# A change to a kernel

A Trainium2 kernel in raw Bass. Each change is traced through the code before it is run; then its result is given, and at the end why.

## The inputs

From the reference program:

~~~python
D_MODEL = 1024
BATCH = 1
SEQ = 512
DEPTH = 2
DEC_BATCH = 8
DEC_SEQ = 8
PAST_LEN = 2048
PAGE_SIZE = 128
N_MIXERS = 2
N_ATTN_LAYERS = (DEPTH + N_MIXERS - 1) // N_MIXERS
N_REC_LAYERS = DEPTH // N_MIXERS
N_HEADS = 16
QK_NOPE = 64
QK_ROPE = 32
V_HEAD = 64
Q_LORA = 512
KV_LORA = 256
ROPE_THETA = 10000.0
SOFTMAX_SCALE = (QK_NOPE + QK_ROPE) ** -0.5
Q_BLOCK = 128
LRU_WIDTH = D_MODEL
N_LRU_BLOCKS = 8
LRU_BLOCK = LRU_WIDTH // N_LRU_BLOCKS
LRU_C = 8.0
REC_CONV_W = 4
D_FF = 3 * D_MODEL
FFN_CONV_W = 3
EPS = 1e-6
kernel_name = "hybrid_mla_rglru_convffn_step"
~~~

The reference program's inputs, by name, type and shape:

~~~text
x_prompt: float32 [1, 512, 1024]
x_sample: float32 [8, 8, 1024]
cache_ckv: float32 [1, 160, 128, 256]
cache_krope: float32 [1, 160, 128, 32]
page_table: int32 [8, 16]
state_lru_h: float32 [1, 8, 1024]
state_lru_conv: float32 [1, 8, 3, 1024]
state_ffn_conv: float32 [2, 8, 2, 3072]
norm_mix: float32 [2, 1024]
norm_ffn: float32 [2, 1024]
attn_w_down: float32 [1, 1024, 800]
attn_g_q_lora: float32 [1, 512]
attn_w_uq: float32 [1, 512, 1536]
attn_g_kv_lora: float32 [1, 256]
attn_g_qn: float32 [1, 64]
attn_g_qr: float32 [1, 32]
attn_g_kn: float32 [1, 64]
attn_g_kr: float32 [1, 32]
attn_w_uk: float32 [1, 256, 16, 64]
attn_w_uv: float32 [1, 256, 16, 64]
attn_w_o: float32 [1, 1024, 1024]
rec_w_in: float32 [1, 1024, 2048]
rec_conv_w: float32 [1, 4, 1024]
rec_conv_b: float32 [1, 1024]
rec_w_a: float32 [1, 8, 128, 128]
rec_b_a: float32 [1, 8, 128]
rec_w_i: float32 [1, 8, 128, 128]
rec_b_i: float32 [1, 8, 128]
rec_lambda: float32 [1, 1024]
rec_w_out: float32 [1, 1024, 1024]
ffn_w_up: float32 [2, 1024, 6144]
ffn_conv_w: float32 [2, 3, 3072]
ffn_conv_b: float32 [2, 3072]
ffn_w_down: float32 [2, 3072, 1024]
~~~

## The kernel

This version passes the check below. Parts that the changes do not touch are left out, as marked.

~~~python
from contextlib import ExitStack
import concourse.bass as bass
from concourse import mybir
F32 = mybir.dt.float32
F32R = mybir.dt.float32r
I32 = mybir.dt.int32
BF16 = mybir.dt.bfloat16
ALU = mybir.AluOpType
ACT = mybir.ActivationFunctionType
AX = mybir.AxisListType
P = 128
D = 1024
# ... lines 13 to 18 left out
QL, KL = 512, 256
HQ = NH * TS
PAGES, PAGE = 16, 128
# ... lines 22 to 44 left out
A_UK, A_CKV, A_OT, A_V, A_QC, A_P = 0, 5120, 8576, 13184, XN, AP_
# ... lines 46 to 50 left out
def build(nc, I, O):
    with ExitStack() as ctx:
# ... lines 53 to 67 left out
        cnat = sb("cnat", [TN, KL + 1])
# ... lines 69 to 114 left out
        def load_tile(sp, t, src, it=0):
# ... lines 116 to 257 left out
        def keep_inputs(dve):
# ... lines 259 to 275 left out
            dve.memset(cnat[:, KL:KL + 1], 1.0)
# ... lines 277 to 283 left out
        onat = area(A_OT + 2304, 5, KL + DR)
# ... lines 285 to 289 left out
        def down_src(t):
            n0 = min(t * P, QL + KL + DR - P)
# ... lines 292 to 301 left out
        def down_pe(pe):
# ... lines 303 to 319 left out
            for i in range(5):
# ... lines 321 to 325 left out
                pe.transpose(ps[0:n, i % 2, KL:KL + DR], krw_rope[:, i * P:i * P + n],
                             ident[0:DR, 0:DR]).then_inc(on_ps, 1)
        def down_act(act):
# ... lines 329 to 341 left out
            inverse_root(act, two(rs[2]), pair(2), KL, d_ln, d_rs, 2)
# ... lines 343 to 347 left out
        def down_dve(dve, ch):
# ... lines 349 to 381 left out
            for i in range(5):
                n = P if i < 4 else TN
                dve.wait_ge(on_ps, i + 1)
                dve.tensor_copy(onat[0:n, i, :], ps[0:n, i % 2, 0:KL + DR]).then_inc(on_ev, 1)
            dve.wait_ge(on_ev, 5)
            dve.tensor_copy(cnat[:, 0:KL], onat[0:TN, 4, 0:KL]).then_inc(on_ev, 1)
        def down_store(sp):
            sp.wait_ge(on_ev, 5)
            sp.dma_start(O["ckv_prompt"][0, 0].rearrange("(i p) c -> p i c", p=P), onat[:, 0:4, 0:KL]).then_inc(s_onat, 16)
            sp.dma_start(O["krope_prompt"][0, 0].rearrange("(i p) c -> p i c", p=P), onat[:, 0:4, KL:KL + DR])\
              .then_inc(s_onat, 16)
            sp.dma_start(O["ckv_sample"][0].rearrange("b t c -> (b t) c"), onat[0:TN, 4, 0:KL]).then_inc(s_onat, 16)
            sp.dma_start(O["krope_sample"][0].rearrange("b t c -> (b t) c"), onat[0:TN, 4, KL:KL + DR])\
# ... lines 395 to 513 left out
        wukT = area(A_P, NH, KL)
# ... lines 515 to 517 left out
        wt_ps, wt_ev, qs_ok, qa_ps, qa_hi, qa_lo = (sem("wt_ps"), sem("wt_ev"), sem("qs_ok"), sem("qa_ps"),
                                                    sem("qa_hi"), sem("qa_lo"))
# ... lines 520 to 523 left out
        def values_pe(pe):
# ... lines 525 to 528 left out
            for h in range(NH):
# ... lines 530 to 532 left out
                for k in range(2):
                    mm = pe.transpose(ps[0:DN, b, (h % 2) * KL + k * P:(h % 2) * KL + (k + 1) * P],
# ... lines 535 to 607 left out
        p_s, p_max, p_exp, p_inv, p_ok, p_t, p_tev, p_o, p_oev, p_n, p_nev = (
            sem("p_s"), sem("p_max"), sem("p_exp"), sem("p_inv"), sem("p_ok"), sem("p_t"), sem("p_tev"),
            sem("p_o"), sem("p_oev"), sem("p_n"), sem("p_nev"))
# ... lines 611 to 633 left out
        def key_norm(dve, j):
            dve.wait_ge(k_rs, j + 1)
            if j >= 2:
                dve.wait_ge(p_n, 2 * (j - 1))
# ... lines 638 to 653 left out
        def new_scores(pe, h):
            if h == 8:
                pe.wait_ge(p_nev, 1)
            pe.matmul(ps[0:TN, 7, (h % 8) * TN:(h % 8 + 1) * TN], kcat[0:96, h % 4, TP:T], qc[0:96, h, TP:T],
                      start=True, stop=True).then_inc(p_n, 1)
# ... lines 659 to 675 left out
        LAG = 3
        def prompt_pe(pe):
            pe.wait_ge(res_l, 2)
            pe.wait_ge(k_rope, 1)
            pe.wait_ge(m_ok, 1)
            pe.wait_ge(qa_lo, 4)
            pe.wait_ge(wt_ev, 16)
            key_pair(pe, 0)
            key_sum(pe, 0)
            for u in range(UNITS + LAG):
                if u < UNITS:
                    h, qb = divmod(u, 4)
                    scores(pe, u)
                    if qb == 3:
                        new_scores(pe, h)
                    if u % 8 == 0 and h // 2 < 7:
                        key_pair(pe, h // 2 + 1)
                    if u % 8 == 4 and h // 2 < 7:
                        key_sum(pe, h // 2 + 1)
                if u >= LAG:
                    probs_turn(pe, u - LAG)
                    if (u - LAG) % 4 == 3 and u - LAG >= 7:
                        attend(pe, (u - LAG) // 4 - 1)
            attend(pe, NH - 1)
        def prompt_act(act):
            key_square(act, 0)
            key_root(act, 0)
            for u in range(UNITS + LAG):
                if u < UNITS:
                    h, qb = divmod(u, 4)
                    n = (qb + 1) * P
                    act.wait_ge(p_max, u + 1)
                    if u >= 4:
                        act.wait_ge(p_t, u - 3)
                    act.activation(pr[u % 4][:, 0:n], ps[:, u % 2, 0:n], ACT.Exp, bias=cols[:, u % 4:u % 4 + 1],
                                   accum_out=cols[:, 4 + u % 4:5 + u % 4]).then_inc(p_exp, 1)
                    if u % 8 == 2 and h // 2 < 7:
                        key_square(act, h // 2 + 1)
                    if u % 8 == 5 and h // 2 < 7:
                        key_root(act, h // 2 + 1)
                if u >= LAG:
                    v = u - LAG
                    h, qb = divmod(v, 4)
                    act.wait_ge(p_t, v + 1)
                    if qb == 0 and h >= 2:
                        act.wait_ge(p_o, h - 1)
                    act.copy(pT[:, h % 2, 0:qb + 1, qb * P:(qb + 1) * P],
                             ps[:, 2 + v % 2, 0:(qb + 1) * P].rearrange("p (k q) -> p k q", q=P)).then_inc(p_tev, 1)
        def prompt_dve(dve):
            dve.wait_ge(res_l, 4)
            dve.wait_ge(wt_ps, 16)
            dve.wait_ge(s_onat, 64)
            for k in range(4):
                ins = dve.tensor_copy(kcat[DN:DN + DR, k, :], krw_rope[:, :])
            ins.then_inc(k_rope, 1)
            key_evacuate(dve, 0)
            key_norm(dve, 0)
            for u in range(UNITS + 1):
                if u < UNITS:
                    h, qb = divmod(u, 4)
                    n = (qb + 1) * P
                    dve.wait_ge(p_s, u + 1)
                    if u >= 4:
                        dve.wait_ge(p_exp, u - 3)
                    dve.tensor_reduce(cols[:, u % 4:u % 4 + 1], ps[:, u % 2, 0:n], AX.X, ALU.max, negate=True)\
                       .then_inc(p_max, 1)
                if u >= 1:
                    v = u - 1
                    m = (v % 4 + 1) * P
                    dve.wait_ge(p_exp, v + 1)
                    dve.reciprocal(cols[:, 8 + v % 4:9 + v % 4], cols[:, 4 + v % 4:5 + v % 4]).then_inc(p_inv, 1)
                    dve.wait_ge(p_inv, v + 1)
                    dve.tensor_scalar(pr[v % 4][:, 0:m], pr[v % 4][:, 0:m], cols[:, 8 + v % 4:9 + v % 4], None,
                                      ALU.mult).then_inc(p_ok, 1)
                if u < UNITS:
                    if u % 8 == 1 and h // 2 < 7:
                        key_evacuate(dve, h // 2 + 1)
                    if u % 8 == 6 and h // 2 < 7:
                        key_norm(dve, h // 2 + 1)
                    if u % 8 == 7 and u >= 15:
# ... lines 756 to 761 stand in the diff
            dve.tensor_copy(oT[:, j, 0:TP], ps[:, 6, :]).then_inc(p_oev, 1)
        def new_block(dve, g):
            dve.wait_ge(p_n, 8 * g + 8)
            for b in range(NB):
                ins = dve.tensor_tensor(snew[0:TN, b, g * 64:(g + 1) * 64].rearrange("p (h t) -> p h t", h=8),
                                        ps[0:TN, 7, :].rearrange("p (h b t) -> p b h t", h=8, b=NB)[:, b],
                                        nmask[:, b * TS:(b + 1) * TS].unsqueeze(1).to_broadcast([TN, 8, TS]), ALU.add)
            ins.then_inc(p_nev, 1)
        cpg = area(A_QC, 2 * PAGES, 260)
        s_all = [area(A_P + i * SEQ_BLOCKS * HQ, SEQ_BLOCKS, HQ) for i in range(2)]
        a_sb = [area(A_P + 2 * SEQ_BLOCKS * HQ + i * 512, 4, HQ) for i in range(2)]
        sqk = area(A_P + 2 * SEQ_BLOCKS * HQ + 1024, 2, 1024)
        ctxT = area(A_CKV, 2, NH, TN)
        ct_hi = area(A_CKV + 2048, 2, 2, P, dt=F32R)
        ct_lo = area(A_CKV + 2560, 2, 2, P, dt=F32R)
        krp = sb("krp", [P, 4, DR])
        krT = sb("krT", [P, 2, P])
        qr_s = sb("qr_s", [P, 2, HQ])
        ssq = sb("ssq", [P, 2, 4 * NH])
        cx = area(A_V, KL)
        mx = area(A_V + 256, P)
        dg = area(A_V + 384, P)
        pg_in = [sem(f"pg_in{i}") for i in range(4)]
        t_ps, t_hi, t_lo, kb_mm, kb_sq, a_ev, b_mm, sq_ok, g_red = (
            sem("t_ps"), sem("t_hi"), sem("t_lo"), sem("kb_mm"), sem("kb_sq"), sem("a_ev"), sem("b_mm"),
            sem("sq_ok"), sem("g_red"))
        g_ln, g_rs, g_s1, g_s = sem("g_ln"), sem("g_rs"), sem("g_s1"), sem("g_s")
        q_hi, q_lo, q_r, n_ok = sem("q_hi"), sem("q_lo"), sem("q_r"), sem("n_ok")
        x_max, x_mt, x_m, x_dg, x_mb, x_sub, x_exp, x_ctx, x_inv, x_cx, x_ct, x_cev = (
            sem("x_max"), sem("x_mt"), sem("x_m"), sem("x_dg"), sem("x_mb"), sem("x_sub"), sem("x_exp"),
            sem("x_ctx"), sem("x_inv"), sem("x_cx"), sem("x_ct"), sem("x_cev"))
        s_init = sem("s_init")
        def page_load(sp, b, par, i, free):
            page = sp.value_load(pt[0:1, bass.ds(b * PAGES + i, 1)], min_val=0, max_val=I["cache_ckv"].shape[1] - 1)
            src = I["cache_ckv"][0][bass.ds(page, 1), :, :].rearrange("a p c -> p (a c)")
            if free and i < 3:
                sp.wait_ge(x_ctx, b - 1)
            elif free or i >= 4 or par:
                sp.wait_ge(t_ps, b * PAGES + i - 3)
            sp.dma_start(cpg[:, par * PAGES + i, 0:KL], src).then_inc(pg_in[i % 4], 16)
            src = I["cache_krope"][0][bass.ds(page, 1), :, :].rearrange("a p c -> p (a c)")
            sp.dma_start(krp[:, i % 4, :], src).then_inc(pg_in[i % 4], 16)
        def turn(pe, b, par, i):
            pe.wait_ge(pg_in[i % 4], 32 * (b * 4 + i // 4 + 1))
            if i >= 2 or par or not isinstance(b, int):
                pe.wait_ge(t_lo, b * PAGES + i - 1)
            bank = 3 + i % 2
            for k in range(2):
                pe.transpose(ps[:, bank, k * P:(k + 1) * P], cpg[:, par * PAGES + i, k * P:(k + 1) * P], ident)
            pe.transpose(ps[0:DR, bank, 2 * P:3 * P], krp[:, i % 4, :], ident).then_inc(t_ps, 1)
        def page_products(pe, b, par, i):
            pe.wait_ge(t_lo, b * PAGES + i + 1)
            later = i >= 1 or par or not isinstance(b, int)
            if i == 0:
                pe.wait_ge(q_lo, b + 1)
            c0 = [0, 384, 768 if par else 896]
            for j in range(3):
                if later:
                    pe.wait_ge(kb_sq, 3 * (b * PAGES + i) - 2 + j)
                    if j == 2:
                        pe.wait_ge(a_ev, b * PAGES + i)
                col = slice(c0[j], c0[j] + 384)
                for k in range(2):
                    pe.matmul(ps[:, j, 0:384], ct_hi[:, i % 2, k, :], uk[:, 0, k, col], start=(k == 0), stop=False)
                    pe.matmul(ps[:, j, 0:384], ct_hi[:, i % 2, k, :], uk[:, 1, k, col], start=False, stop=False)
                    mm = pe.matmul(ps[:, j, 0:384], ct_lo[:, i % 2, k, :], uk[:, 0, k, col], start=False,
                                   stop=(k == 1))
                mm.then_inc(kb_mm, 1)
            g = i // 4
            if i % 4 == 0 and (g >= 2 or par or not isinstance(b, int)):
                pe.wait_ge(g_s, b * 4 + g - 1)
            pe.matmul(ps[:, 5 + g % 2, (i % 4) * HQ:(i % 4 + 1) * HQ], krT[DN:DN + DR, i % 2, :],
                      qr_s[DN:DN + DR, par, :], start=True, stop=True).then_inc(b_mm, 1)
        def tail_pe(pe, b, par, i):
            if i == 3:
                pe.wait_ge(x_max, b + 1)
                pe.wait_ge(x_cev, b + 1)
                pe.transpose(ps[:, 7, 0:P], mx, ident).then_inc(x_mt, 1)
            if i == 5:
                pe.wait_ge(x_dg, b + 1)
                pe.matmul(ps[:, 7, P:2 * P], ones, dg, start=True, stop=True).then_inc(x_mb, 1)
            if 9 <= i <= 13:
                if i == 9:
                    pe.wait_ge(x_exp, b + 1)
                for k in range(4 * (i - 9), min(4 * (i - 9) + 4, SEQ_BLOCKS)):
                    n = P if k < PAGES else TN
                    rhs = cpg[:, par * PAGES + k, 0:KL + 1] if k < PAGES else cnat[:, :]
                    mm = pe.matmul(ps[:, 7, 0:KL + 1], s_all[par][0:n, k, :], rhs, start=(k == 0),
                                   stop=(k == SEQ_BLOCKS - 1))
                if i == 13:
                    mm.then_inc(x_ctx, 1)
            if i == 15:
                pe.wait_ge(x_cx, b + 1)
                for k in range(2):
                    mm = pe.transpose(ps[:, 7, k * P:(k + 1) * P], cx[:, k * P:(k + 1) * P], ident)
                mm.then_inc(x_ct, 1)
        def seq_pe(pe, b, par, tail, last):
            for i in range(PAGES):
                if i < PAGES - 1:
                    turn(pe, b, par, i + 1)
                elif not last:
                    turn(pe, b + 1, 1 - par, 0)
                page_products(pe, b, par, i)
                if tail:
                    tail_pe(pe, b - 1, 1 - par, i)
        def hi_act(act, b, par, i):
            act.wait_ge(t_ps, b * PAGES + i + 1)
            if i >= 2 or par or not isinstance(b, int):
                act.wait_ge(kb_mm, 3 * (b * PAGES + i - 1))
            act.copy(ct_hi[:, i % 2, :, :].rearrange("p a b -> p (a b)"), ps[:, 3 + i % 2, 0:KL]).then_inc(t_hi, 1)
        def group_act(act, b, g):
            act.wait_ge(sq_ok, b * PAGES + 4 * g + 4)
            v = ssq[:, g % 2, :]
            act.activation(v, v, ACT.Ln, bias=EPS, scale=1.0 / DN).then_inc(g_ln, 1)
            act.wait_ge(g_ln, b * 4 + g + 1)
            act.activation(v, v, ACT.Exp, scale=-0.5).then_inc(g_rs, 1)
        def query_act(act, b, par, first):
            if not first:
                act.wait_ge(kb_mm, 3 * PAGES * (b - 1))
            c0 = 768 if par else 1152
            act.copy(uk[:, 0, :, c0:c0 + P], f32(qabs[0][:, :, bass.ds(b, 1), :]).rearrange("p k a q -> p k (a q)"))\
               .then_inc(q_hi, 1)
        def query_dve(dve, b, par, first):
            if not first:
                dve.wait_ge(kb_mm, 3 * PAGES * (b - 1))
                dve.wait_ge(b_mm, PAGES * (b - 1))
                dve.wait_ge(x_ctx, b - 1)
            c0 = 768 if par else 1152
            dve.tensor_copy(uk[:, 1, :, c0:c0 + P], f32(qabs[1][:, :, bass.ds(b, 1), :]).rearrange("p k a q -> p k (a q)"))
            dve.tensor_copy(qr_s[DN:DN + DR, par, :], snew[DN:DN + DR, bass.ds(b, 1), :].rearrange("p a q -> p (a q)"))
            dve.tensor_copy(s_all[par][0:TN, PAGES, :], snew[0:TN, bass.ds(b, 1), :].rearrange("p a q -> p (a q)"))\
               .then_inc(q_lo, 1)
        def seq_act(act, b, par, tail, last):
            for i in range(PAGES):
                if i == 8 and not last:
                    query_act(act, b + 1, 1 - par, isinstance(b, int) and b == 0)
                if i < PAGES - 1:
                    hi_act(act, b, par, i + 1)
                elif not last:
                    hi_act(act, b + 1, 1 - par, 0)
                for j in range(3):
                    act.wait_ge(kb_mm, 3 * (b * PAGES + i) + j + 1)
                    if j == 0 and (i >= 2 or par or not isinstance(b, int)):
                        act.wait_ge(sq_ok, b * PAGES + i - 1)
                    if j < 2:
                        dst, src = sqk[:, i % 2, j * 384:(j + 1) * 384], ps[:, j, 0:384]
                    else:
                        dst, src = sqk[:, i % 2, 768:1024], ps[:, 2, P * par:P * par + 256]
                    act.activation(dst, src, ACT.Square).then_inc(kb_sq, 1)
                if i % 4 == 0 and (i or par or not isinstance(b, int)):
                    group_act(act, b if i else b - 1, i // 4 - 1 if i else 3)
                if tail and i == 7:
                    act.wait_ge(x_sub, b)
                    act.activation(s_all[1 - par].rearrange("p a b -> p (a b)"),
                                   s_all[1 - par].rearrange("p a b -> p (a b)"), ACT.Exp).then_inc(x_exp, 1)
        def lo_dve(dve, b, par, i):
            dve.wait_ge(t_hi, b * PAGES + i + 1)
            if i >= 2 or par or not isinstance(b, int):
                dve.wait_ge(b_mm, b * PAGES + i - 1)
            dve.tensor_copy(krT[DN:DN + DR, i % 2, :], ps[0:DR, 3 + i % 2, 2 * P:3 * P])
            dve.tensor_tensor(ct_lo[:, i % 2, :, :].rearrange("p a b -> p (a b)"), ps[:, 3 + i % 2, 0:KL],
                              f32(ct_hi[:, i % 2, :, :]).rearrange("p a b -> p (a b)"), ALU.subtract).then_inc(t_lo, 1)
        def group_dve(dve, b, par, g):
            n = b * 4 + g
            dve.wait_ge(g_rs, n + 1)
            dve.wait_ge(a_ev, b * PAGES + 4 * g + 4)
            dst = s_all[par][:, 4 * g:4 * g + 4, :].rearrange("p a (h t) -> p (a h) t", t=TS)
            dve.tensor_tensor(dst, a_sb[g % 2].rearrange("p a (h t) -> p (a h) t", t=TS),
                              ssq[:, g % 2, :].unsqueeze(2).to_broadcast([P, 4 * NH, TS]), ALU.mult).then_inc(g_s1, 1)
            dve.wait_ge(g_s1, n + 1)
            dve.wait_ge(b_mm, b * PAGES + 4 * g + 4)
            flat = s_all[par][:, 4 * g:4 * g + 4, :].rearrange("p a q -> p (a q)")
            dve.tensor_tensor(flat, flat, ps[:, 5 + g % 2, :], ALU.add).then_inc(g_s, 1)
        def tail_dve(dve, b, par, i):
            if i == 2:
                dve.wait_ge(g_s, 4 * b + 4)
                dve.wait_ge(q_lo, b + 1)
                dve.tensor_reduce(mx, s_all[par].rearrange("p k q -> p q k"), AX.X, ALU.max).then_inc(x_max, 1)
            if i == 4:
                dve.wait_ge(x_mt, b + 1)
                dve.tensor_reduce(cols[:, 12:13], ps[:, 7, 0:P], AX.X, ALU.max).then_inc(x_m, 1)
                dve.wait_ge(x_m, b + 1)
                dve.tensor_scalar(dg, ident, cols[:, 12:13], None, ALU.mult).then_inc(x_dg, 1)
            if i == 6:
                dve.wait_ge(x_mb, b + 1)
                dve.tensor_tensor(s_all[par], s_all[par],
                                  ps[:, 7, P:2 * P].unsqueeze(1).to_broadcast([P, SEQ_BLOCKS, HQ]), ALU.subtract)\
                   .then_inc(x_sub, 1)
            if i == 14:
                dve.wait_ge(x_ctx, b + 1)
                dve.reciprocal(cols[:, 13:14], ps[:, 7, KL:KL + 1]).then_inc(x_inv, 1)
                dve.wait_ge(x_inv, b + 1)
                dve.tensor_scalar(cx, ps[:, 7, 0:KL], cols[:, 13:14], None, ALU.mult).then_inc(x_cx, 1)
            if i == 15:
                dve.wait_ge(x_ct, b + 1)
                for k in range(2):
                    ins = dve.tensor_copy(ctxT[:, k, :, bass.ds(b * TS, TS)],
                                          ps[:, 7, k * P:(k + 1) * P].rearrange("p (h t) -> p h t", t=TS))
                ins.then_inc(x_cev, 1)
        def seq_dve(dve, b, par, tail, last):
            for i in range(PAGES):
                if i < PAGES - 1:
                    lo_dve(dve, b, par, i + 1)
                elif not last:
                    lo_dve(dve, b + 1, 1 - par, 0)
                n = b * PAGES + i
                q0 = 0 if par else 256
                dve.wait_ge(kb_sq, 3 * n + 3)
                dve.tensor_copy(a_sb[(i // 4) % 2][:, i % 4, :], ps[:, 2, q0:q0 + HQ]).then_inc(a_ev, 1)
                dve.tensor_reduce(ssq[:, (i // 4) % 2, (i % 4) * NH:(i % 4 + 1) * NH],
                                  sqk[:, i % 2, :].rearrange("p (h e) -> p h e", e=DN), AX.X, ALU.add)\
                   .then_inc(sq_ok, 1)
                if i % 4 == 1 and (i > 1 or par or not isinstance(b, int)):
                    if i == 1:
                        group_dve(dve, b - 1, 1 - par, 3)
                    else:
                        group_dve(dve, b, par, i // 4 - 1)
                if tail:
                    tail_dve(dve, b - 1, 1 - par, i)
                if i == 14 and not last:
# ... lines 982 to 991 stand in the diff
                seq_pe(pe, r * 2 + 2, 0, True, False)
            seq_pe(pe, LAST, 1, True, True)
            for i in range(PAGES):
                tail_pe(pe, LAST, 1, i)
            pe.wait_ge(s_uv, 32)
            pe.wait_ge(x_cev, NB + 1)
            for h in range(NH):
                r = slice(DV * (h % 2), DV * (h % 2) + DV)
                for k in range(2):
                    mm = pe.matmul(ps[r, 0, (h // 2) * TN:(h // 2 + 1) * TN], uv2[:, k, h * DV:(h + 1) * DV],
                                   ctxT[:, k, h, :], start=(k == 0), stop=(k == 1))
            mm.then_inc(o_mm, 1)
        uv2 = area(A_UK, 2, D)
# ... lines 1005 to 1013 stand in the diff
                seq_act(act, r * 2 + 2, 0, True, False)
            seq_act(act, LAST, 1, True, True)
            group_act(act, LAST, 3)
            act.wait_ge(x_sub, NB)
            act.activation(s_all[1].rearrange("p a b -> p (a b)"), s_all[1].rearrange("p a b -> p (a b)"),
                           ACT.Exp).then_inc(x_exp, 1)
            split_hi(act, WO0)
            act.wait_ge(x_cev, NB + 1)
            for c in range(DC):
                if c == 0:
                    act.wait_ge(o_ev, 1)
                act.copy(o_hi[:, c, :], oT[:, c, :]).then_inc(d_hi, 1)
# ... lines 1026 to 1036 stand in the diff
                seq_dve(dve, r * 2 + 2, 0, True, False)
            seq_dve(dve, LAST, 1, True, True)
            group_dve(dve, LAST, 1, 3)
            for i in range(PAGES):
                tail_dve(dve, LAST, 1, i)
            dve.wait_ge(o_mm, 1)
            dve.tensor_copy(oT[:, :, TP:T], ps[:, 0, :].rearrange("p (c t) -> p c t", c=DC)).then_inc(o_ev, 1)
            for c in range(DC):
                dve.wait_ge(d_hi, c + 7)
                if c >= DC - 2:
                    dve.wait_ge(d_lo, c + 1)
# ... lines 1048 to 1055 stand in the diff
                for par in range(2):
                    for i in range(PAGES):
                        page_load(sp, r * 2 + 2 + par, par, i, True)
            sp.wait_ge(kb_mm, 3 * PAGES * NB)
            sp.dma_start(uv2, I["attn_w_uv"][0].rearrange("(k p) h d -> p k (h d)", p=P)).then_inc(s_uv, 16)
        def proj_src(name):
            w = I[name][0].rearrange("(k p) n -> p k n", p=P)
            return lambda d: w[:, :, d * P:(d + 1) * P]
        def proj_act(act, t0, i, split):
            for d in range(DC):
                if t0 + d + 1 > split:
                    split_hi(act, t0 + d + 1)
                x_added(act, t0 + d)
                norm_chunk_act(act, i, d)
        def proj_dve(dve, t0, i):
            for d in range(DC):
                add_x(dve, t0 + d, d)
                x_added(dve, t0 + d)
                norm_chunk_dve(dve, i, d)
        def proj_pool(pool, t0, i):
            for d in range(DC):
                split_lo(pool, t0 + d + 1)
                norm_add(pool, i, d)
        def attention_out_pe(pe):
            for d in range(DC):
                tile_product(pe, WO0 + d, WO0 + d + 6, o_hi, o_lo,
                             ready=(lambda k: pe.wait_ge(d_lo, k + 7)) if d == 0 else None).then_inc(w_used, 1)
        def rec_out_pe(pe):
            for part in (range(DC - 1), range(DC - 1, DC)):
                for d in range(2):
                    mm = tile_product(pe, OUT0 + d, OUT0 + d + 6, h_hi, h_lo, part=part,
                                      ready=(lambda k: pe.wait_ge(r_yl, k + 1)) if d == 0 else None)
                    if part[0]:
                        mm.then_inc(w_used, 1)
            states_pe(pe)
            for d in range(2, DC):
                tile_product(pe, OUT0 + d, OUT0 + d + 6, h_hi, h_lo).then_inc(w_used, 1)
        fnat = area(AP_, FF)
        frow = area(AP_, FF)
        FT = (FW - 1) * (1 + NB)
        ftail = snew[:].rearrange("p a b -> p (a b)")[:, 0:2 * FC * FT].rearrange("p (f t) -> p f t", f=FC)
        GB = TP + FW - 1
        gb = area(R1, 2, GB + NB * (FW - 1 + TS))
        CBN = GB + NB * (FW - 1 + TS) - (FW - 1)
        cb = area(R1 + 2 * 594, 2, CBN + FW - 1)
        hf = area(R1 + 4 * 594, 2, T)
        fpar = sb("fpar", [P, FC, F_ALL])
        SG = FW - 1 + TS
        S = {k: sem(f"f_{k}") for k in ("nat", "par", "parev", "conv", "silu", "h", "ch", "tail", "tailev", "store")}
        def gate_out(dve, pr_, buf, pad, w):
            dve.tensor_tensor(buf[:, pad:pad + HT], ps[:, 2 * pr_, 0:HT], rs[0][:, 0:HT], ALU.mult)
            dve.tensor_tensor(buf[:, pad + HT:pad + TP], ps[:, 2 * pr_ + 1, 0:TP - HT], rs[0][:, HT:TP], ALU.mult)
            dst = buf[:, TP + pad:TP + pad + NB * w].rearrange("p (b t) -> p b t", t=w)[:, :, pad:pad + TS]
            return dve.tensor_tensor(dst, ps[:, 2 * pr_ + 1, TP - HT:HT].rearrange("p (b t) -> p b t", t=TS),
                                     rs[0][:, TP:T].rearrange("p (b t) -> p b t", t=TS), ALU.mult)
        def ffn_load(sp, l, t0):
            for row, src in ((F_ST, I["state_ffn_conv"][l].rearrange("b w d -> (b w) d")),
                             (F_CW, I["ffn_conv_w"][l]), (F_CB, I["ffn_conv_b"][l:l + 1, :])):
                sp.dma_start(fnat[row:row + src.shape[0], :], src).then_inc(S["nat"], 16)
            up = I["ffn_w_up"][l].rearrange("(k p) n -> p k n", p=P)
            dn = I["ffn_w_down"][l].rearrange("(s k p) n -> s p k n", p=P, k=TF)
            with sp.Fori(0, THIRDS) as s:
                with sp.Fori(0, 4) as r:
                    for j in range(4):
                        col = (s * TF + r * 2 + j // 2) * P + (j % 2) * FF
                        load_tile(sp, t0 + j, up[:, :, bass.ds(col, P)], s * 6 + r)
                with sp.Fori(0, 2) as r:
                    for j in range(4):
                        src = dn[bass.ds(s, 1), :, :, bass.ds(r * 512 + j * P, P)]
                        load_tile(sp, t0 + 16 + j, src.rearrange("a p k n -> p (a k) n"), s * 6 + r)
        def ffn_pe(pe, l, t0, i):
            def up(s, r, first):
                for j in range(2):
                    t = t0 + 2 * j
                    it = s * 6 + r
                    tile_product(pe, t, t + 6, xn_hi, xn_lo, it,
                                 ready=norm_ready(pe, i) if first and j == 0 else None).then_inc(w_used, 1)
                    if first and j == 0:
                        norm_sum(pe, i)
                        pe.wait_ge(S["nat"], 48 * l + 48)
# ... lines 1136 to 1647 left out
_OUTS = [("y_prompt", (1, TP, D)), ("y_sample", (NB, TS, D)), ("ckv_prompt", (1, 1, TP, KL)),
         ("krope_prompt", (1, 1, TP, DR)), ("ckv_sample", (1, NB, TS, KL)), ("krope_sample", (1, NB, TS, DR)),
# ... lines 1650 to 1680 left out
    arrays, I, O = {}, {}, {}
# ... lines 1682 to 1684 left out
        I[name] = nc.dram_tensor(f"in_{name}", a.shape, _mybir.dt.from_np(a.dtype), kind="ExternalInput").ap()
# ... lines 1686 to 1690 left out
~~~

## The check

Each version is built for the chip and then run in the instruction-level simulator with its race detector on. The run must end, and the outputs must be finite and agree with the reference within bounds. A version can fail by a data race, a semaphore race, a deadlock, NaN or inf, wrong values, a read of memory that it has not written, or a refusal by the build. The simulator fills memory that was never written with NaN and refuses most reads of bytes that still belong to an earlier tile. The race detector takes semaphore waits and drains, with what follows from them, as order. Queue order serves between TensorE's matmuls and transposes, except in the row-tile case below; on another engine it does not order a compute instruction's write after an earlier compute instruction's read, whatever the distance. It also counts as data races, when nothing orders them, two engines on one PSUM bank and 32-partition quadrant, reads included; two matmuls from different row tiles of one tiling mode into one bank and quadrant; and two Pool instructions in which different Q7 cores both read or both write the same 16 partitions, the cores being counted from each operand's start partition. A wait on an engine's compute instruction covers its earlier compute instructions. Most reads of SBUF or PSUM bytes last written under another tensor's name are refused, padding included.

## Change 1, to the kernel above

~~~diff
--- before.py
+++ after.py
@@ -756,6 +756,8 @@
                         outputs(dve, u // 8 - 1)
                     if u in (32, UNITS - 1):
                         new_block(dve, 0 if u == 32 else 1)
+                    if u == 32:
+                        dve.memset(cpg[:, 0:PAGES, KL:KL + 1], 1.0).then_inc(s_init, 1)
             outputs(dve, 7)
         def outputs(dve, j):
             dve.wait_ge(p_o, 2 * j + 2)
@@ -982,10 +984,10 @@
                     query_dve(dve, b + 1, 1 - par, isinstance(b, int) and b == 0)
         LAST = NB - 1
         def sample_pe(pe):
+            turn(pe, 0, 0, 0)
             pe.wait_ge(p_oev, 8)
             pe.wait_ge(p_nev, 2)
-            pe.wait_ge(s_init, 1)
-            turn(pe, 0, 0, 0)
+            pe.wait_ge(s_init, 2)
             seq_pe(pe, 0, 0, False, False)
             with pe.Fori(0, 3) as r:
                 seq_pe(pe, r * 2 + 1, 1, True, False)
@@ -1005,9 +1007,9 @@
         o_hi, o_lo = h_hi, h_lo
         o_mm, o_ev = sem("o_mm"), sem("o_ev")
         def sample_act(act):
+            hi_act(act, 0, 0, 0)
             act.wait_ge(qa_lo, 4)
             query_act(act, 0, 0, True)
-            hi_act(act, 0, 0, 0)
             seq_act(act, 0, 0, False, False)
             with act.Fori(0, 3) as r:
                 seq_act(act, r * 2 + 1, 1, True, False)
@@ -1026,11 +1028,11 @@
         def sample_dve(dve):
             dve.wait_ge(p_tev, UNITS)
             dve.wait_ge(p_o, NH)
+            lo_dve(dve, 0, 0, 0)
             dve.memset(s_all[0][TN:P, PAGES, :], NEG).then_inc(x_cev, 1)
             dve.memset(s_all[1][TN:P, PAGES, :], NEG)
-            dve.memset(cpg[:, :, KL:KL + 1], 1.0).then_inc(s_init, 1)
+            dve.memset(cpg[:, PAGES:2 * PAGES, KL:KL + 1], 1.0).then_inc(s_init, 1)
             query_dve(dve, 0, 0, True)
-            lo_dve(dve, 0, 0, 0)
             seq_dve(dve, 0, 0, False, False)
             with dve.Fori(0, 3) as r:
                 seq_dve(dve, r * 2 + 1, 1, True, False)
@@ -1048,8 +1050,10 @@
                 dve.tensor_tensor(o_lo[:, c, :], oT[:, c, :], f32(o_hi[:, c, :]), ALU.subtract).then_inc(d_lo, 1)
         def sample_sp(sp):
             sp.wait_ge(s_pt, 16)
-            sp.wait_ge(s_init, 1)
+            sp.wait_ge(p_n, 8)
             for b in range(2):
+                if b:
+                    sp.wait_ge(s_init, 2)
                 for i in range(PAGES):
                     page_load(sp, b, b % 2, i, False)
             with sp.Fori(0, 3) as r:
~~~

### Trace

1. Hunks in order.
 - prompt_dve, u == 32: new memset of `cpg[:, 0:PAGES, KL:KL + 1]`, s_init +1.
 - sample_pe: `turn(pe, 0, 0, 0)` (bank 3, t_ps, pg_in[0]) moves ahead of the p_oev, p_nev and s_init waits; s_init now 2.
 - sample_act: `hi_act(act, 0, 0, 0)` (ct_hi slot 0, bank 3, t_hi) moves ahead of `query_act(act, 0, 0, True)` (uk half 0, columns 1152:1280, q_hi).
 - sample_dve: `lo_dve(dve, 0, 0, 0)` moves ahead of the memsets; the cpg memset shrinks to pages 16..31.
 - sample_sp: the first wait becomes p_n >= 8; b = 1 waits s_init >= 2.

2. Does the early memset hit live qc data? cpg starts at A_QC with 260 words a page, so pages 0..15 cover words 0..4159. qc's declaration is left out; `qc[0:96, h, TP:T]` with T = 576 suggests 576 words a head, which puts those pages inside heads 0..7 (0..4607). new_block(dve, 0) waits `p_n, 8 * g + 8` = 8. PE raises p_n to 8 at u = 31, after scores 0..31, and matmuls complete in program order. The reads of heads 0..7 are finished on that layout.

3. Page loads on SP for b = 0: pages 0..3 start after p_n >= 8, and page i >= 4 waits t_ps >= i - 3. They write columns 0:256, and the memset writes column 256, so the bytes are disjoint. Pages 16..31 cover words 4160..8319, heads 7..14; b = 1 waits s_init 2, which DVE gives after `p_o, NH`. That wait covers PE's earlier score reads. It closes.

4. s_init counts: +1 at u = 32, +1 in sample_dve, total 2. Both increments come from DVE in order, and every wait asks for 2. PE's context matmul reads column 256 of both halves after that wait. No count is ambiguous.

5. Bank 3 for the early turn: probs_turn of v = 63 used bank 2 + 1 = 3, and ACT copies it out with p_tev 64. attend(15) needs pT of head 15; its body is left out, but its input comes from those copies. turn(0) writes only bank 3; turn(1), bank 4, stays behind the p_oev and p_nev waits. Nothing printed fails here.

6. Deadlock? turn(0) needs pg_in[0] >= 32, from SP after p_n 8. hi_act needs t_ps 1, lo_dve needs t_hi 1, and then DVE gives s_init 2, which PE awaits. SP's page 4 needs t_ps 1, already given. No cycle.

7. What orders query_act(0) before its reader? It writes `uk[:, 0, :, c0:c0 + P]` with c0 = 1152 and increments q_hi. page_products(0, 0, 0) has `c0 = [0, 384, 768 if par else 896]`, so j = 2 reads `uk[:, 0, k, col]` over 896:1280, including 1152:1279. Its waits are `t_lo >= 1` and `q_lo >= 1`; `later` is False, so there are no others.

8. Before the change, ACT ran query_act and then hi_act. t_hi 1 covered the query copy, lo_dve waited t_hi 1 and gave t_lo 1, and PE waited that. The chain carried the copy without any q_hi wait.

9. After the change, t_hi 1 is the increment of an instruction that ACT issues before the query copy. t_lo 1 therefore covers hi_act(0) but not the query copy.

10. Could another wait cover the copy? q_lo comes from query_dve, which with first=True has no wait at all. s_init 2 follows lo_dve on DVE and brings only t_hi 1. turn(pe, 0, 0, 1) waits pg_in[1] >= 32 and, with i = 1, par = 0 and an integer b, no t_lo. kb_sq and a_ev are skipped at i = 0. q_hi is waited in none of these printed bodies. The next ACT event, t_hi 2 from hi_act(0, 0, 1), does cover the copy, but reaches PE as t_lo 2, first needed by page_products i = 1. So ACT's write and PE's read at i = 0, j = 2 have no order.

11. Later sequences: query_act(b + 1) runs at i == 8, ahead of hi_act(b + 1, ..., 0) at i = 15, so t_hi covers it there. Only b = 0 is exposed. query_dve(0) still reaches PE through q_lo 1.

12. Weighing: the missing edge is structural and holds on every schedule. DVE's memsets and copies may give ACT time to finish first, so finite, correct values are possible, yet the race detector counts only waits. The forecast is a data race on uk half 0, columns 1152:1280, between ACT's copy in query_act and PE's first page products. The space, counts and bank moves show no earlier fault.

Verdict before the run: it fails with a data race (chance of passing: 4 in 100).

### Result

The version failed with a data race.

~~~text
RaceCondition: Single-core race (core 0)
READ(split_0_5120_58) without proper synchronization with prior op WRITE(split_0_5120_58) which is Activation instruction #280, but this READ is only synchronized with Activation instructions through #279.
Prior Instruction I-2899 : ACT TensorCopy wait:S[qa_lo]>=4 out=[dt.float32r@split_0_5120_58_set+1152:[[5120, 128], [1280, 2], [1, 128]]] in=[dt.float32@whi_set:[[2048, 128], [1024, 2], [1, 128]]]  update:S[q_hi]++1
Current Instruction I-10032 :  PE Matmult out=[dt.float32@ps_set+1024:[[4096, 128], [1, 384]]] in=[dt.float32r@split_0_5120_58_set+896:[[5120, 128], [1, 384]], dt.float32r@split_7168_512_60_set:[[512, 128], [1, 128]]] start_tensor_calc=True stop_tensor_calc=False tile_size=(128, 128) tile_position=(0, 0) 
~~~

## Trying a fix

Steps 7 to 10 found this. The message's ACT copy at +1152 with `update:S[q_hi]++1` is #280; PE's Matmult reads from +896, synchronized only through #279. PE needs a `q_hi` wait before its first products; there it keeps the early `hi_act`.

~~~diff
--- before.py
+++ after.py
@@ -989,4 +989,5 @@
             pe.wait_ge(p_nev, 2)
             pe.wait_ge(s_init, 2)
+            pe.wait_ge(q_hi, 1)
             seq_pe(pe, 0, 0, False, False)
             with pe.Fori(0, 3) as r:
~~~

`q_hi` reaches 1 when the first query copy completes, so every product of sequence 0 follows it. Later query copies precede a `t_hi` that PE already receives through `t_lo`. ACT needs only `t_ps` 1 and `qa_lo` 4 before that copy, and PE gives `t_ps` 1 first, so no cycle appears. The increment to 2 follows the counted one on ACT. The remaining risk is a hidden race around the early page loads or the early turn in bank 3. Chance of passing: 85 in 100.

The patched version passed the check.

The run confirms that `pe.wait_ge(q_hi, 1)` in `sample_pe` cures the race and that no other fault shows in the simulator; the patched version was not run on a chip. All moves of the change stay. The wait also holds back `turn(pe, 0, 0, 1)`, which reads no query column; placed beside the `q_lo` wait in `page_products`, it would leave that turn free.

## Why change 1 failed

The deciding rule is the detector's: only semaphore waits and drains, with what follows from them, order two engines, and no drain is printed here. The Trainium skill's page "Trainium Architecture — The Big Picture" likewise says that the engines run in parallel and that one does not hold back another unless a semaphore stands between them. Before the change the query copy preceded `hi_act`, so `t_hi` and then `t_lo` carried it to PE. A chip is therefore exposed: PE could take stale or partial query columns. Not run there.

The trace in hindsight. The forecast was right. Steps 7 to 10 decided it, and the message confirms them. One detail of step 1 is wrong: the first wait of `sample_sp` is still `s_pt` 16, and `p_n` 8 replaces the second wait, on `s_init`. Step 12 says that the detector counts only waits, although it also counts drains. Neither slip touches the verdict. Steps 2 and 3 rested on a guessed qc layout of 576 words a head, and step 5 on left-out bodies of `attend` and `probs_turn`; the patched version's pass supports these moves in the simulator only. Step 11's claim that only b = 0 is exposed agrees with the printed order, where `query_act` at i == 8 precedes the next sequence's first `hi_act`, and with the pass of a patch that waits `q_hi` for b = 0 alone.

To carry over. When an instruction is moved ahead of another on its engine, list what the moved one's semaphore increment used to cover, and check that each write or read it no longer covers is still ordered before the conflicting access on another engine, by a wait or a drain or what follows from them, above all in the first trip where conditional waits are skipped.
